# Prompt attention: how the per-pair store of the output tile is synchronised with the vector engine's normalisation

A Trainium2 kernel in raw Bass, reviewed for correctness before it was run.

## The reference

~~~python
import math
import jax, jax.numpy as jnp
from jax import lax
import numpy as np
D_MODEL = 1024
BATCH = 1
SEQ = 1024
DEPTH = 2
DEC_BATCH = 8
DEC_SEQ = 1
PAST_LEN = 2048
PAGE_SIZE = 128
HEAD_DIM = 64
CONV_WIDTH = 256
CONV_K = 3
MLA_HEADS = 8
Q_RANK = 256
KV_RANK = 128
QK_NOPE = 64
QK_ROPE = 32
V_DIM = 64
ROPE_THETA = 10000.0
Q_BLOCK = 128
MLSTM_HEADS = 4
MLSTM_DH = 64
MLSTM_WIDTH = MLSTM_HEADS * MLSTM_DH
MLSTM_CHUNK = 64
MIX_WIDTH = CONV_WIDTH + MLA_HEADS * V_DIM + MLSTM_WIDTH
N_MIX_HEADS = MIX_WIDTH // HEAD_DIM
N_IN = 3 * CONV_WIDTH + Q_RANK + KV_RANK + QK_ROPE + 4 * MLSTM_WIDTH + 2 * MLSTM_HEADS
N_GROUPS = 4
EXPERTS_PER_GROUP = 8
N_EXPERTS = N_GROUPS * EXPERTS_PER_GROUP
TOP_K = 2
D_EXPERT = 256
MOE_BLOCK = 128
D_PLE = 256
DN_ALPHA = (2 * DEPTH) ** 0.25
DN_BETA = (8 * DEPTH) ** -0.25
LN_EPS = 1e-5
RMS_EPS = 1e-6
kernel_name = "hymba_conv_mla_mlstm_hmoe_step"
def layer_norm(x, g, b):
    xf = x.astype(jnp.float32)
    mu = jnp.mean(xf, -1, keepdims=True)
    var = jnp.mean(jnp.square(xf - mu), -1, keepdims=True)
    return ((xf - mu) * lax.rsqrt(var + LN_EPS) * g + b).astype(x.dtype)
def rms_norm(x, g):
    xf = x.astype(jnp.float32)
    return (xf * lax.rsqrt(jnp.mean(xf * xf, -1, keepdims=True) + RMS_EPS) * g).astype(x.dtype)
def rope(x, pos):
    half = QK_ROPE // 2
    inv = ROPE_THETA ** (-jnp.arange(half, dtype=jnp.float32) / half)
    ang = pos.astype(jnp.float32)[:, None] * inv
    ang = ang.reshape(ang.shape[:1] + (1,) * (x.ndim - 3) + ang.shape[1:])
    cos, sin = jnp.cos(ang), jnp.sin(ang)
    xf = x.astype(jnp.float32)
    x1, x2 = xf[..., :half], xf[..., half:]
    return jnp.concatenate([x1 * cos - x2 * sin, x1 * sin + x2 * cos], -1).astype(x.dtype)
def short_conv(u, buf, w):
    L = u.shape[1]
    full = jnp.concatenate([buf.astype(u.dtype), u], axis=1)
    y = full[:, 0:L] * w[0]
    for j in range(1, CONV_K):
        y = y + full[:, j:j + L] * w[j]
    return y, full[:, L:]
def mla_prompt_attention(q_nope, q_rope, k_nope, k_rope, v):
    B, S, H, _ = q_nope.shape
    scale = (QK_NOPE + QK_ROPE) ** -0.5
    kpos = jnp.arange(S)
    def block(i):
        qs = i * Q_BLOCK
        qn = lax.dynamic_slice_in_dim(q_nope, qs, Q_BLOCK, axis=1)
        qr = lax.dynamic_slice_in_dim(q_rope, qs, Q_BLOCK, axis=1)
        s = (jnp.einsum('bqhd,bkhd->bhqk', qn, k_nope, preferred_element_type=jnp.float32)
             + jnp.einsum('bqhd,bkd->bhqk', qr, k_rope, preferred_element_type=jnp.float32)) * scale
        qpos = qs + jnp.arange(Q_BLOCK)
        s = jnp.where(kpos[None, :] <= qpos[:, None], s, -jnp.inf)
        p = jax.nn.softmax(s, axis=-1)
        return jnp.einsum('bhqk,bkhd->bqhd', p.astype(v.dtype), v)
    out = lax.map(block, jnp.arange(S // Q_BLOCK))
    return jnp.moveaxis(out, 0, 1).reshape(B, S, H, V_DIM)
def mla_sample_attention(q_nope, q_rope, ckv_all, krope_all, w_uk, w_uv, past_len):
    S = q_nope.shape[1]
    scale = (QK_NOPE + QK_ROPE) ** -0.5
    q_lat = jnp.einsum('bshd,rhd->bshr', q_nope, w_uk)
    s = (jnp.einsum('bshr,bkr->bhsk', q_lat, ckv_all, preferred_element_type=jnp.float32)
         + jnp.einsum('bshd,bkd->bhsk', q_rope, krope_all, preferred_element_type=jnp.float32)) * scale
    kpos = jnp.arange(ckv_all.shape[1])
    qpos = past_len + jnp.arange(S)
    s = jnp.where(kpos[None, :] <= qpos[:, None], s, -jnp.inf)
    p = jax.nn.softmax(s, axis=-1)
    o_lat = jnp.einsum('bhsk,bkr->bshr', p.astype(ckv_all.dtype), ckv_all)
    return jnp.einsum('bshr,rhd->bshd', o_lat, w_uv)
def mlstm_chunkwise(q, k, v, ig, lf, C0, n0, m0):
    B, L, NH, DH = q.shape
    f32 = jnp.float32
    cl = MLSTM_CHUNK if L % MLSTM_CHUNK == 0 else L
    nc = L // cl
    def to_chunks(a):
        a = a.astype(f32).reshape((B, nc, cl) + a.shape[2:])
        return jnp.moveaxis(a, (1, 3), (0, 2))
    qc, kc, vc = to_chunks(q), to_chunks(k.astype(f32) * (DH ** -0.5)), to_chunks(v)
    ic, fc = to_chunks(ig), to_chunks(lf)
    causal = jnp.tril(jnp.ones((cl, cl), bool))
    def step(carry, xs):
        C, n, m = carry
        qb, kb, vb, ib, fb = xs
        b = jnp.cumsum(fb, axis=-1)
        log_d = jnp.where(causal, b[..., :, None] - b[..., None, :] + ib[..., None, :], -jnp.inf)
        m_inter = b + m[..., None]
        m_t = jnp.maximum(m_inter, jnp.max(log_d, axis=-1))
        d = jnp.exp(log_d - m_t[..., None])
        w_inter = jnp.exp(m_inter - m_t)
        s = jnp.einsum('bhtd,bhsd->bhts', qb, kb) * d
        num = jnp.einsum('bhts,bhsv->bhtv', s, vb) + w_inter[..., None] * jnp.einsum('bhvd,bhtd->bhtv', C, qb)
        den = jnp.sum(s, -1) + w_inter * jnp.einsum('bhd,bhtd->bht', n, qb)
        h = num / jnp.maximum(jnp.abs(den), jnp.exp(-m_t))[..., None]
        m_new = m_t[..., -1]
        w_old = jnp.exp(b[..., -1] + m - m_new)
        w_s = jnp.exp(b[..., -1:] - b + ib - m_new[..., None])
        C_new = w_old[..., None, None] * C + jnp.einsum('bhs,bhsv,bhsd->bhvd', w_s, vb, kb)
        n_new = w_old[..., None] * n + jnp.einsum('bhs,bhsd->bhd', w_s, kb)
        return (C_new, n_new, m_new), h
    (C, n, m), h = lax.scan(step, (C0.astype(f32), n0.astype(f32), m0.astype(f32)), (qc, kc, vc, ic, fc))
    h = jnp.moveaxis(h, (0, 2), (1, 3)).reshape(B, L, NH, DH)
    return h, C.astype(C0.dtype), n.astype(n0.dtype), m.astype(m0.dtype)
def grouped_experts(xf, expert_idx, expert_w, e_gate, e_up, e_down):
    T, D = xf.shape
    A = T * TOP_K
    flat_e = expert_idx.reshape(A)
    flat_t = jnp.repeat(jnp.arange(T, dtype=jnp.int32), TOP_K)
    flat_w = expert_w.reshape(A)
    order = jnp.argsort(flat_e)
    se = flat_e[order]
    counts = jnp.bincount(flat_e, length=N_EXPERTS)
    padded = (counts + MOE_BLOCK - 1) // MOE_BLOCK * MOE_BLOCK
    pad_end = jnp.cumsum(padded)
    pad_start = pad_end - padded
    start = jnp.cumsum(counts) - counts
    dest = pad_start[se] + jnp.arange(A) - start[se]
    n_blocks = -(-A // MOE_BLOCK) + N_EXPERTS
    n_rows = n_blocks * MOE_BLOCK
    row_tok = jnp.full((n_rows,), T, jnp.int32).at[dest].set(flat_t[order])
    row_w = jnp.zeros((n_rows,), xf.dtype).at[dest].set(flat_w[order].astype(xf.dtype))
    blk_expert = jnp.minimum(jnp.searchsorted(pad_end, jnp.arange(n_blocks) * MOE_BLOCK, side='right'), N_EXPERTS - 1)
    x_rows = jnp.concatenate([xf, jnp.zeros((1, D), xf.dtype)], 0)[row_tok].reshape(n_blocks, MOE_BLOCK, D)
    def run(args):
        xb, e = args
        hb = jax.nn.silu(xb @ e_gate[e]) * (xb @ e_up[e])
        return hb @ e_down[e]
    y_rows = lax.map(run, (x_rows, blk_expert)).reshape(n_rows, D)
    return jax.ops.segment_sum(y_rows * row_w[:, None], row_tok, num_segments=T + 1)[:T]
def hier_moe(xf, w_group, b_group, w_expert, b_expert, e_gate, e_up, e_down):
    T = xf.shape[0]
    g_logits = (xf @ w_group).astype(jnp.float32) + b_group
    g_prob = jax.nn.softmax(g_logits, axis=-1)
    g_sel = jnp.argmax(g_logits, axis=-1)
    g_w = jnp.max(g_prob, axis=-1, keepdims=True)
    e_logits = ((xf @ w_expert).astype(jnp.float32) + b_expert).reshape(T, N_GROUPS, EXPERTS_PER_GROUP)
    e_in = e_logits[jnp.arange(T), g_sel]
    top_w, top_i = lax.top_k(jax.nn.softmax(e_in, axis=-1), TOP_K)
    top_w = top_w / jnp.sum(top_w, -1, keepdims=True) * g_w
    expert_idx = g_sel[:, None] * EXPERTS_PER_GROUP + top_i
    return grouped_experts(xf, expert_idx, top_w, e_gate, e_up, e_down)
def hybrid_layer(x, p, pos, conv_buf, C0, n0, m0, past_ckv, past_krope, lw):
    (w_in, conv_w, q_norm_g, w_uq, kv_norm_g, w_ukv, mlstm_gate_b, mix_norm_g, w_out,
     ln1_g, ln1_b, w_group, b_group, w_expert, b_expert, e_gate, e_up, e_down,
     w_pe, w_pg, ln2_g, ln2_b) = lw
    B, L, D = x.shape
    f32 = jnp.float32
    z = jnp.einsum('bld,dn->bln', x, w_in)
    sizes = [CONV_WIDTH] * 3 + [Q_RANK, KV_RANK, QK_ROPE] + [MLSTM_WIDTH] * 4 + [MLSTM_HEADS] * 2
    cuts = [int(c) for c in np.cumsum(sizes)[:-1]]
    cb, cc, ch, c_q, c_kv, k_r, mq, mk, mv, mo, mi, mf = jnp.split(z, cuts, axis=-1)
    conv_out, conv_state = short_conv(cc * ch, conv_buf, conv_w)
    y_conv = cb * conv_out
    q = jnp.einsum('blr,rn->bln', rms_norm(c_q, q_norm_g), w_uq).reshape(B, L, MLA_HEADS, QK_NOPE + QK_ROPE)
    q_nope, q_rope = q[..., :QK_NOPE], rope(q[..., QK_NOPE:], pos)
    ckv = rms_norm(c_kv, kv_norm_g)
    krope = rope(k_r, pos)
    w_kv = w_ukv.reshape(KV_RANK, MLA_HEADS, QK_NOPE + V_DIM)
    w_uk, w_uv = w_kv[..., :QK_NOPE], w_kv[..., QK_NOPE:]
    if past_ckv is None:
        k_nope = jnp.einsum('blr,rhd->blhd', ckv, w_uk)
        v = jnp.einsum('blr,rhd->blhd', ckv, w_uv)
        att = mla_prompt_attention(q_nope, q_rope, k_nope, krope, v)
    else:
        att = mla_sample_attention(q_nope, q_rope, jnp.concatenate([past_ckv, ckv], 1),
                                   jnp.concatenate([past_krope, krope], 1), w_uk, w_uv, past_ckv.shape[1])
    y_mla = att.reshape(B, L, MLA_HEADS * V_DIM)
    ig = mi.astype(f32) + mlstm_gate_b[:MLSTM_HEADS].astype(f32)
    lf = jax.nn.log_sigmoid(mf.astype(f32) + mlstm_gate_b[MLSTM_HEADS:].astype(f32))
    heads = lambda a: a.reshape(B, L, MLSTM_HEADS, MLSTM_DH)
    h_m, C1, n1, m1 = mlstm_chunkwise(heads(mq), heads(mk), heads(mv), ig, lf, C0, n0, m0)
    y_mlstm = jax.nn.sigmoid(mo) * h_m.reshape(B, L, MLSTM_WIDTH).astype(x.dtype)
    y = jnp.concatenate([y_conv, y_mla, y_mlstm], -1).reshape(B, L, N_MIX_HEADS, HEAD_DIM)
    y = rms_norm(y, mix_norm_g.reshape(N_MIX_HEADS, HEAD_DIM)).reshape(B, L, MIX_WIDTH)
    h1 = layer_norm(DN_ALPHA * x + jnp.einsum('blm,md->bld', y, w_out), ln1_g, ln1_b)
    moe = hier_moe(h1.reshape(B * L, D), w_group, b_group, w_expert, b_expert, e_gate, e_up, e_down).reshape(B, L, D)
    ple = jnp.einsum('blp,pd->bld', p, w_pe) * jax.nn.sigmoid(jnp.einsum('bld,de->ble', h1, w_pg))
    out = layer_norm(DN_ALPHA * h1 + moe + ple, ln2_g, ln2_b)
    return out, ckv, krope, conv_state, C1, n1, m1
def setup_inputs(seed: int = 0) -> dict:
    key = jax.random.key(seed)
    ks = iter(jax.random.split(key, 48))
    nrm = lambda shape, scale=1.0: scale * jax.random.normal(next(ks), shape, jnp.float32)
    gain = lambda shape: 1.0 + nrm(shape, 0.02)
    n_pages = PAST_LEN // PAGE_SIZE
    n_phys = (DEC_BATCH * n_pages * 5 + 3) // 4
    inp = {}
    inp['x_prompt'] = nrm((BATCH, SEQ, D_MODEL))
    inp['x_sample'] = nrm((DEC_BATCH, DEC_SEQ, D_MODEL))
    inp['cache_ckv'] = nrm((DEPTH, n_phys, PAGE_SIZE, KV_RANK))
    inp['cache_krope'] = nrm((DEPTH, n_phys, PAGE_SIZE, QK_ROPE))
    inp['state_conv'] = nrm((DEPTH, DEC_BATCH, CONV_K - 1, CONV_WIDTH))
    inp['state_mlstm_C'] = nrm((DEPTH, DEC_BATCH, MLSTM_HEADS, MLSTM_DH, MLSTM_DH), 0.1)
    inp['state_mlstm_n'] = nrm((DEPTH, DEC_BATCH, MLSTM_HEADS, MLSTM_DH), 0.1)
    inp['state_mlstm_m'] = nrm((DEPTH, DEC_BATCH, MLSTM_HEADS))
    perm = jax.random.permutation(next(ks), n_phys)
    inp['page_table'] = perm[:DEC_BATCH * n_pages].reshape(DEC_BATCH, n_pages).astype(jnp.int32)
    inp['p_prompt'] = nrm((DEPTH, BATCH, SEQ, D_PLE))
    inp['p_sample'] = nrm((DEPTH, DEC_BATCH, DEC_SEQ, D_PLE))
    inp['ln0_g'] = gain((D_MODEL,))
    inp['ln0_b'] = nrm((D_MODEL,), 0.02)
    inp['w_in'] = nrm((DEPTH, D_MODEL, N_IN), D_MODEL ** -0.5)
    inp['conv_w'] = nrm((DEPTH, CONV_K, CONV_WIDTH), CONV_K ** -0.5)
    inp['q_norm_g'] = gain((DEPTH, Q_RANK))
    inp['w_uq'] = nrm((DEPTH, Q_RANK, MLA_HEADS * (QK_NOPE + QK_ROPE)), Q_RANK ** -0.5)
    inp['kv_norm_g'] = gain((DEPTH, KV_RANK))
    inp['w_ukv'] = nrm((DEPTH, KV_RANK, MLA_HEADS * (QK_NOPE + V_DIM)), KV_RANK ** -0.5)
    inp['mlstm_gate_b'] = jnp.concatenate([nrm((DEPTH, MLSTM_HEADS), 0.1),
                                           jnp.linspace(3.0, 6.0, MLSTM_HEADS)[None, :] + nrm((DEPTH, MLSTM_HEADS), 0.1)], -1)
    inp['mix_norm_g'] = gain((DEPTH, MIX_WIDTH))
    inp['w_out'] = nrm((DEPTH, MIX_WIDTH, D_MODEL), MIX_WIDTH ** -0.5 * DN_BETA)
    inp['ln1_g'] = gain((DEPTH, D_MODEL))
    inp['ln1_b'] = nrm((DEPTH, D_MODEL), 0.02)
    inp['w_group'] = nrm((DEPTH, D_MODEL, N_GROUPS), D_MODEL ** -0.5)
    inp['b_group'] = nrm((DEPTH, N_GROUPS), 0.01)
    inp['w_expert'] = nrm((DEPTH, D_MODEL, N_EXPERTS), D_MODEL ** -0.5)
    inp['b_expert'] = nrm((DEPTH, N_EXPERTS), 0.01)
    inp['e_gate'] = nrm((DEPTH, N_EXPERTS, D_MODEL, D_EXPERT), D_MODEL ** -0.5)
    inp['e_up'] = nrm((DEPTH, N_EXPERTS, D_MODEL, D_EXPERT), D_MODEL ** -0.5)
    inp['e_down'] = nrm((DEPTH, N_EXPERTS, D_EXPERT, D_MODEL), D_EXPERT ** -0.5 * DN_BETA)
    inp['w_pe'] = nrm((DEPTH, D_PLE, D_MODEL), D_PLE ** -0.5 * DN_BETA)
    inp['w_pg'] = nrm((DEPTH, D_MODEL, D_MODEL), D_MODEL ** -0.5)
    inp['ln2_g'] = gain((DEPTH, D_MODEL))
    inp['ln2_b'] = nrm((DEPTH, D_MODEL), 0.02)
    return inp
def reference(x_prompt, x_sample, cache_ckv, cache_krope, state_conv, state_mlstm_C, state_mlstm_n, state_mlstm_m,
              page_table, p_prompt, p_sample, ln0_g, ln0_b, w_in, conv_w, q_norm_g, w_uq, kv_norm_g, w_ukv,
              mlstm_gate_b, mix_norm_g, w_out, ln1_g, ln1_b, w_group, b_group, w_expert, b_expert,
              e_gate, e_up, e_down, w_pe, w_pg, ln2_g, ln2_b):
    B, S, _ = x_prompt.shape
    DB, DS, _ = x_sample.shape
    dt = x_prompt.dtype
    n_pages = PAST_LEN // PAGE_SIZE
    pos_p = jnp.arange(S)
    pos_s = PAST_LEN + jnp.arange(DS)
    hp = layer_norm(x_prompt, ln0_g, ln0_b)
    hs = layer_norm(x_sample, ln0_g, ln0_b)
    st_p, st_s = [], []
    for i in range(DEPTH):
        lw = (w_in[i], conv_w[i], q_norm_g[i], w_uq[i], kv_norm_g[i], w_ukv[i], mlstm_gate_b[i], mix_norm_g[i],
              w_out[i], ln1_g[i], ln1_b[i], w_group[i], b_group[i], w_expert[i], b_expert[i], e_gate[i], e_up[i],
              e_down[i], w_pe[i], w_pg[i], ln2_g[i], ln2_b[i])
        hp, *sp = hybrid_layer(hp, p_prompt[i], pos_p,
                               jnp.zeros((B, CONV_K - 1, CONV_WIDTH), dt),
                               jnp.zeros((B, MLSTM_HEADS, MLSTM_DH, MLSTM_DH), dt),
                               jnp.zeros((B, MLSTM_HEADS, MLSTM_DH), dt),
                               jnp.zeros((B, MLSTM_HEADS), dt), None, None, lw)
        past_ckv = cache_ckv[i][page_table].reshape(DB, n_pages * PAGE_SIZE, KV_RANK)
        past_kr = cache_krope[i][page_table].reshape(DB, n_pages * PAGE_SIZE, QK_ROPE)
        hs, *ss = hybrid_layer(hs, p_sample[i], pos_s, state_conv[i], state_mlstm_C[i], state_mlstm_n[i],
                               state_mlstm_m[i], past_ckv, past_kr, lw)
        st_p.append(sp)
        st_s.append(ss)
    ckv_p, krope_p, conv_p, C_p, n_p, m_p = [jnp.stack(a) for a in zip(*st_p)]
    ckv_s, krope_s, conv_s, C_s, n_s, m_s = [jnp.stack(a) for a in zip(*st_s)]
    return (hp, hs, ckv_p, krope_p, conv_p, C_p, n_p, m_p, ckv_s, krope_s, conv_s, C_s, n_s, m_s)
_drawn_inputs = setup_inputs
def setup_inputs(seed=0):
    import zlib
    import numpy as np
    out = dict(_drawn_inputs(seed))
    spreads = {}
    factors = {'q_norm_g': 5.196,
     'kv_norm_g': 2.847,
     'mix_norm_g': 3.824,
     'b_group': 8.0,
     'b_expert': 5.776}
    for name, (base, spread) in spreads.items():
        noise = np.random.default_rng([zlib.crc32(name.encode()), seed]).standard_normal(out[name].shape)
        drawn = base * np.exp(spread * noise) if base else spread * noise
        out[name] = __import__('jax').numpy.asarray(drawn.astype(out[name].dtype))
    for name, factor in factors.items():
        out[name] = (out[name] * factor).astype(out[name].dtype)
    return out
~~~

## The kernel before

This version failed with a data race:

~~~text
RaceCondition: Single-core race (core 0)
READ(at_y) without proper synchronization with prior op WRITE(at_y) which is DVE instruction #607, but this READ is only synchronized with DVE instructions through #606. The current op is SDMA packets on HWDGE queue of Activation (qActDynamicHW) engines 0,1,2,3,4,5,6,7,8,9,10,11,12,13,14,15 (#62 on engine 0).
Prior Instruction I-4115 : DVE TensorTensor wait:S[tp_done0]>=80 out=[dt.float32@at_y_set+1408:[[2048, 128], [1, 128]]] in=[dt.float32@at_tp0_set:[[512, 128], [1, 128]], dt.float32@at_inv_set+6:[[8, 128], [1, 2], [0, 64]]] op=AluOpType.mult  update:S[copied0]++1
Current Instruction I-4414 : ACT DMACopy wait:S[y_ready]>=32 out=[dt.float32@scratch_Y_set+640:[[1024, 128], [131072, 8], [1, 128]]] in=[dt.float32@at_y_set+1024:[[2048, 128], [128, 8], [1, 128]]] queue=qActDynamicHW mode=Copy oob_is_err=True cce_op=AluOpType.bypass single_packet=False ant_dge_precooked=True  update:S[y_stored1]+=16
~~~

Parts that the change does not touch are left out, as marked.

~~~python
from contextlib import ExitStack, nullcontext
import concourse.bass as bass
from concourse import mybir
F32 = mybir.dt.float32
I32 = mybir.dt.int32
ALU = mybir.AluOpType
ACT = mybir.ActivationFunctionType
AX = mybir.AxisListType
ds = bass.ds
P = 128
D = 1024
KC = D // P
SEQ, DECB, PAST = 1024, 8, 2048
DEPTH = 2
TP = SEQ // P
NT = TP + 1
ROWS = NT * P
N_IN = 2216
PAD = 2
CONVW, QR, KVR, ROPE, NOPE, VD = 256, 256, 128, 32, 64, 64
H, QK = 8, 96
HALF = ROPE // 2
NH, DH, MW = 4, 64, 256
C_CB, C_CC, C_CH, C_Q = 0, 256, 512, 768
C_KV, C_KR = C_Q + QR, C_Q + QR + KVR
C_MQ = C_KR + ROPE
C_MK, C_MV, C_MO, C_MI = C_MQ + MW, C_MQ + 2 * MW, C_MQ + 3 * MW, C_MQ + 4 * MW
MLA_COLS = QR + KVR + ROPE
NE, NG, EPG, DE = 32, 4, 8, 256
DPLE = 256
ALPHA = (2 * DEPTH) ** 0.25
LN_EPS, RMS_EPS = 1e-5, 1e-6
SCALE = float(QK) ** -0.5
PAGES, PAGE = PAST // P, P
NEG = -1e30
BLOCKS = -(-2 * (SEQ + DECB) // P) + NE
XROWS = 2 * (SEQ + DECB) + P
# ... lines 38 to 53 left out
class Phase:
# ... lines 55 to 60 left out
    def sb(self, name, shape, dt=F32):
        return self.ctx.enter_context(self.nc.sbuf_tensor(name, shape, dt))
    def ps(self, name, shape, dt=F32):
        return self.ctx.enter_context(self.nc.psum_tensor(name, shape, dt))
    def sem(self, name):
        s = self.ctx.enter_context(self.nc.semaphore(name))
# ... lines 67 to 95 left out
LX = KVR
class PagedCache:
    COUNTS = (32, 7 * H, 5 * TP)
# ... lines 99 to 113 left out
Z_CHUNKS = [(c, min(512, N_IN - c)) for c in range(0, N_IN, 512)]
NZ = len(Z_CHUNKS)
R_SLOTS = 3
# ... lines 117 to 307 left out
def mla_prepare(nc, d, layer, ident, cache):
    with Phase(nc) as ph:
# ... lines 310 to 345 left out
        with nc.Block() as block:
# ... lines 347 to 410 left out
            def _(dve):
                NORM_STEPS, ROTATE_STEPS = 10, 7
# ... lines 413 to 453 left out
                    st.did(dve.tensor_tensor(t4[:, 1], q2, sinb, ALU.mult))
                    st.did(dve.tensor_tensor(t4[:, 2], q1, sinb, ALU.mult))
                    st.did(dve.tensor_tensor(t4[:, 3], q2, cosb, ALU.mult))
                    st.wait()
                    st.did(dve.tensor_tensor(q1, t4[:, 0], t4[:, 1], ALU.subtract))
                    st.did(dve.tensor_tensor(q2, t4[:, 2], t4[:, 3], ALU.add))
                    st.wait()
                    dve.sem_inc(q_rot, 1)
                    st.end()
                dve.sem_inc(ms_ready, 1)
                dve.sem_inc(kT_ready, 1)
                for s in range(2):
                    dve.sem_inc(c_stored[s], 16)
                dve.memset(kpad[:, :, :], 0.0).then_inc(w_split, 1)
                dve.wait_ge(g_loaded, 48)
                normalise(0, 0, 0)
                skewed_turns(dve, turn)
            @block.tensor
            def _(pe):
                def queries(t):
                    pe.wait_ge(q_rot, t + 1)
                    for n in range(2):
                        for h in range(4):
                            last = pe.transpose(qtp[n][:, h, :], q[:, 4 * n + h, :], ident[:, :])
                        last.then_inc(qt_done, 1)
                def turn(t, s, r, first, last_tile):
                    pe.wait_ge(lat_ready, t + 1)
                    for c in range(2):
                        pe.transpose(tp[:, c, :], cqn[:, c * P:(c + 1) * P], ident[:, :])
                    pe.transpose(tp[:, 2, :], ckvn[:, s, :], ident[:, :])
                    pe.transpose(tp[0:QK, 3, :], kpad[:, s, :], ident[:, :]).then_inc(tp_done, 1)
                    if not first:
                        queries(t - 1)
                    pe.wait_ge(cT_ready, t + 1)
                    for n in range(2):
                        for c in range(2):
                            last = pe.matmul(qp[n][:, :, :].rearrange("p h n -> p (h n)"), cT[:, s, c, :], wuq[:, c, 4 * QK * n:4 * QK * (n + 1)],
                                             start=(c == 0), stop=(c == 1))
                        last.then_inc(q_done, 1)
                    pe.wait_ge(kT_ready, 3 * t + 1)
                    for h in range(H):
                        last = pe.matmul(ktp[h // 4][:, h % 4, :], wuk[:, h, :], cT[:, s, 2, :], start=True, stop=True)
                    last.then_inc(kv_done, 1)
                    pe.wait_ge(v_ready, t + 1)
                    pe.matmul(vp[:, :], cT[:, s, 2, :], wuv[:, :, :].rearrange("p h n -> p (h n)"), start=True, stop=True).then_inc(kv_done, 1)
                pe.wait_ge(w_loaded, 32)
                pe.wait_ge(w_split, 3)
                skewed_turns(pe, turn)
                queries(NT - 1)
PAIRS = H // 2
AT_ORDER = [(7, 0), (6, 1), (5, 2), (4, 3)]
AT_AHEAD = 3
AT_UNITS = [(j, s, qb) for j in range(PAIRS) for turn in AT_ORDER for s in range(2) for qb in turn]
class TurnedGroups:
    def __init__(self):
        self.of_unit, self.of_output = {}, {}
        count = [0, 0]
        for n in range(len(AT_UNITS) + 2):
            if n < len(AT_UNITS):
                _, s, qb = AT_UNITS[n]
                parts = [(1, range(0, 4)), (0, range(4, qb + 1))] if qb >= 4 else [(1 - s, range(0, qb + 1))]
                self.of_unit[n] = [(e, count[e] + (0 if k == 0 or parts[0][0] != e else 1), blocks) for k, (e, blocks) in enumerate(parts)]
                for e, _ in parts:
                    count[e] += 1
            if n >= 2 and AT_UNITS[n - 2][1] == 1:
                self.of_output[n - 2] = count[0]
                count[0] += 1
def attention(nc, d, layer, ident, cache):
    units, turned = AT_UNITS, TurnedGroups()
    finished = lambda n: 0 <= n < len(units) and units[n][1] == 1
    order = {n: i for i, n in enumerate(n for n in range(len(units)) if finished(n))}
    with Phase(nc) as ph:
        qT = ph.sb("at_qT", [QK, 2, 2, SEQ])
        kT = ph.sb("at_kT", [QK, 2, 2, SEQ])
        v = ph.sb("at_v", [P, 2, TP, 2 * VD])
        mask = ph.sb("at_mask", [P, P])
        wide = [[ph.sb(f"at_{name}{s}{size}", [P, 4 * (2 - size), P]) for s in range(2)] for name in ("p", "pT") for size in range(2)]
        probs, pT = wide[0:2], wide[2:4]
        mx = ph.sb("at_mx", [P, 4])
        nmx = ph.sb("at_nmx", [P, 4])
        total = ph.sb("at_total", [P, 4])
        inv = ph.sb("at_inv", [P, 2, 2, 2])
        oT = ph.sb("at_oT", [P, 2, P])
        y = ph.sb("at_y", [P, 2, TP, 2 * VD])
        sc = [ph.ps(f"at_s{i}", [P, SEQ]) for i in range(2)] + [ph.ps("at_s2", [P, 512])]
        tp = [ph.ps(f"at_tp{i}", [P, 4, P]) for i in range(2)]
        op = ph.ps("at_o", [P, P])
        mask_loaded, loaded, y_stored = ph.sem("mask_loaded"), ph.sem2("loaded"), ph.sem2("y_stored")
        s_done, steps, mx_ready, p_ready = ph.sem("s_done"), ph.sem("steps"), ph.sem("mx_ready"), ph.sem("p_ready")
        tp_done, copied = ph.sem2("tp_done"), ph.sem2("copied")
        o_done, oT_ready, y_ready = ph.sem("o_done"), ph.sem("oT_ready"), ph.sem("y_ready")
        scores_of = lambda n: sc[2] if units[n][2] < 4 else sc[units[n][1]]
        small = lambda n: int(units[n][2] < 4)
        cw = ph.sb("cv_w", [P, CONVW, 3])
        cwr = ph.sb("cv_wr", [P, 3, CONVW])
        cch = ph.sb("cv_cch", [P, 3, 2 * CONVW])
        cb = ph.sb("cv_b", [P, CONVW])
        u = ph.sb("cv_u", [P, 3, CONVW])
        yc = ph.sb("cv_y", [P, CONVW])
        past = ph.sb("cv_past", [DECB, 2, CONVW])
        cv_w, cv_in, cv_out, cv_state = (d["sw"][n] for n in ("cv_w", "cv_in", "cv_out", "cv_state"))
        cv, paced = ph.sem("cv"), ph.sem("paced")
        with nc.Block() as block:
            @block.sync
            def _(sp):
                sp.dma_start(mask[:, :], d["c_causal"]).then_inc(mask_loaded, 16)
                for j in range(PAIRS):
                    if j >= 2:
                        sp.wait_ge(o_done, 8 * (j - 1))
                    sp.dma_start(qT[:, j % 2], d["QT"][2 * j:2 * j + 2, :, 0:SEQ].rearrange("h p n -> p h n")).then_inc(loaded[j % 2], 16)
                    sp.dma_start(kT[:, j % 2], d["KT"][2 * j:2 * j + 2, :, 0:SEQ].rearrange("h p n -> p h n")).then_inc(loaded[j % 2], 16)
                    sp.dma_start(v[:, j % 2], d["V"][0:SEQ, 2 * j * VD:(2 * j + 2) * VD].rearrange("(b p) n -> p b n", p=P)).then_inc(loaded[j % 2], 16)
                    if j:
                        cache.load(sp, d, layer, cache.COUNTS[0] + 14 * (j - 1), 14 if j < PAIRS - 1 else 28, 1)
            @block.tensor
            def _(pe):
                def scores(n):
                    j, s, qb = units[n]
                    pe.wait_ge(loaded[j % 2], 48 * (j // 2 + 1))
                    before = n - (2 if small(n) else 4)
                    if before >= 0:
                        pe.wait_ge(p_ready, before + 1)
                    keys = (qb + 1) * P
                    for c in range(0, keys, 512):
                        last = pe.matmul(scores_of(n)[:, c:min(c + 512, keys)], qT[:, j % 2, s, qb * P:(qb + 1) * P],
                                         kT[:, j % 2, s, c:min(c + 512, keys)], start=True, stop=True)
                    last.then_inc(s_done, 1)
                def transposes(n):
                    pe.wait_ge(p_ready, n + 1)
                    for e, k, blocks in turned.of_unit[n]:
                        if k:
                            pe.wait_ge(copied[e], k)
                        for kb in blocks:
                            last = pe.transpose(tp[e][:, kb % 4, :], probs[small(n)][units[n][1]][:, kb, :], ident[:, :])
                        last.then_inc(tp_done[e], 1)
                def weighted(n):
                    j, _, qb = units[n]
                    for m in (n - 2, n):
                        for e, k, _ in turned.of_unit[m]:
                            pe.wait_ge(copied[e], k + 1)
                    if order[n]:
                        pe.wait_ge(oT_ready, order[n])
                    for kb in range(qb + 1):
                        for s in range(2):
                            last = pe.matmul(op[s * VD:(s + 1) * VD, :], v[:, j % 2, kb, s * VD:(s + 1) * VD], pT[small(n)][s][:, kb, :],
                                             start=(kb == 0), stop=(kb == qb), skip_group_check=True)
                    last.then_inc(o_done, 1)
                def output_turned(n):
                    k = turned.of_output[n]
                    pe.wait_ge(oT_ready, order[n] + 1)
                    pe.wait_ge(copied[0], k)
                    pe.transpose(tp[0][:, 0, :], oT[:, order[n] % 2, :], ident[:, :]).then_inc(tp_done[0], 1)
                for n in range(AT_AHEAD):
                    scores(n)
                for n in range(len(units) + 2):
                    if n < len(units):
                        transposes(n)
                    if n + AT_AHEAD < len(units):
                        scores(n + AT_AHEAD)
                    if finished(n - 2):
                        output_turned(n - 2)
                    if finished(n - 1):
                        weighted(n - 1)
            @block.vector
            def _(dve):
                st = Steps(dve, steps, 0, 0)
                dve.wait_ge(mask_loaded, 16)
                def maximum(n):
                    qb, k = units[n][2], n % 4
                    out = scores_of(n)
                    dve.wait_ge(s_done, n + 1)
                    diag = out[:, qb * P:(qb + 1) * P]
                    st.did(dve.tensor_tensor(diag, diag, mask[:, :], ALU.add))
                    st.wait()
                    st.did(dve.tensor_reduce(mx[:, k:k + 1], out[:, 0:(qb + 1) * P], AX.X, ALU.max))
                    st.wait()
                    dve.tensor_scalar(nmx[:, k:k + 1], mx[:, k:k + 1], -SCALE, None, ALU.mult).then_inc(mx_ready, 1)
                def copies(n):
                    for e, k, blocks in turned.of_unit[n]:
                        if e == 0:
                            dve.wait_ge(tp_done[0], k + 1)
                            dve.tensor_copy(pT[small(n)][units[n][1]][:, blocks[0]:blocks[-1] + 1, :],
                                            tp[0][:, blocks[0] % 4:blocks[-1] % 4 + 1, :]).then_inc(copied[0], 1)
                def normalised(n):
                    j, _, qb = units[n]
                    if qb == AT_ORDER[0][0] and j >= 2:
                        dve.wait_ge(y_stored[j % 2], 16 * (j // 2))
                    dve.wait_ge(tp_done[0], turned.of_output[n] + 1)
                    dve.tensor_tensor(y[:, j % 2, qb, :].rearrange("p (s n) -> p s n", s=2), tp[0][:, 0, :].rearrange("p (s n) -> p s n", s=2),
                                      inv[:, n // 4 % 2, small(n), :].unsqueeze(2).broadcast_to([P, 2, VD]), ALU.mult).then_inc(copied[0], 1)
                    dve.sem_inc(y_ready, 1)
                for n in range(AT_AHEAD):
                    maximum(n)
                for n in range(len(units) + 2):
                    if n < len(units):
                        copies(n)
                        dve.wait_ge(p_ready, n + 1)
                        st.did(dve.reciprocal(inv[:, n // 4 % 2, small(n), units[n][1]:units[n][1] + 1], total[:, n % 4:n % 4 + 1]))
                        st.wait()
                    if n + AT_AHEAD < len(units):
                        maximum(n + AT_AHEAD)
                    if finished(n - 2):
                        normalised(n - 2)
            @block.scalar
            def _(act):
                def exponentials(n):
                    _, s, qb = units[n]
                    k = n % 4
                    act.wait_ge(mx_ready, n + 1)
                    act.activation(probs[small(n)][s][:, 0:qb + 1, :].rearrange("p b n -> p (b n)"), scores_of(n)[:, 0:(qb + 1) * P], ACT.Exp,
                                   bias=nmx[:, k:k + 1], scale=SCALE, accum_out=total[:, k:k + 1]).then_inc(p_ready, 1)
                def copies(n):
                    for e, k, blocks in turned.of_unit[n]:
                        if e == 1:
                            act.wait_ge(tp_done[1], k + 1)
                            act.activation(pT[small(n)][units[n][1]][:, blocks[0]:blocks[-1] + 1, :],
                                           tp[1][:, blocks[0] % 4:blocks[-1] % 4 + 1, :], ACT.Copy).then_inc(copied[1], 1)
                def output_out(n):
                    act.wait_ge(o_done, order[n] + 1)
                    act.activation(oT[:, order[n] % 2, :], op[:, :], ACT.Copy).then_inc(oT_ready, 1)
                def pair_stored(j):
                    act.wait_ge(y_ready, 8 * (j + 1))
                    act.dma_start(d["Y"][0:SEQ, CONVW + 2 * j * VD:CONVW + (2 * j + 2) * VD].rearrange("(b p) n -> p b n", p=P),
                                  y[:, j % 2]).then_inc(y_stored[j % 2], 16)
                for n in range(AT_AHEAD):
                    exponentials(n)
                for n in range(len(units) + 2):
                    if n < len(units):
                        copies(n)
                    if n + AT_AHEAD < len(units):
                        exponentials(n + AT_AHEAD)
                    if finished(n - 1):
                        output_out(n - 1)
                    if n % 16 == 2 and n > 2:
                        pair_stored(n // 16 - 1)
                pair_stored(PAIRS - 1)
                for s in range(2):
                    act.wait_ge(y_stored[s], 16 * PAIRS // 2)
            @block.gpsimd
            def _(pool):
                IN_ALL = 64 * TP + 48
                pool.dma_start(cwr[:, :, :].rearrange("p k n -> p (k n)"),
                               d["conv_w"].rearrange("l k n -> l (k n)")[ds(layer, 1), :].broadcast_to([P, 3 * CONVW])).then_inc(cv_w, 16)
                pool.wait_ge(cv_w, 16 * (layer + 1))
                pool.sem_inc(paced, 1)
                def gated(st, n):
                    for k in range(3):
                        st.did(pool.tensor_tensor(yc[0:n, :] if k == 0 else cch[0:n, k, 0:CONVW], u[0:n, k, :], cwr[0:n, k, :], ALU.mult))
                    for k in range(1, 3):
                        st.wait()
                        st.did(pool.tensor_tensor(yc[0:n, :], yc[0:n, :], cch[0:n, k, 0:CONVW], ALU.add))
                    st.wait()
                    st.did(pool.tensor_tensor(yc[0:n, :], yc[0:n, :], cb[0:n, :], ALU.mult))
                    st.wait()
                with pool.Fori(0, TP) as t:
                    st = Steps(pool, cv, t, 9)
                    for k in range(3):
                        pool.dma_start(cch[:, k, :], d["Z"][ds(t * P + k, P), C_CC:C_CC + 2 * CONVW]).then_inc(cv_in, 16)
                    pool.dma_start(cb[:, :], d["Z"][ds(PAD + t * P, P), C_CB:C_CB + CONVW]).then_inc(cv_in, 16)
                    pool.wait_ge(cv_in, IN_ALL * layer + 64 * (t + 1))
                    for k in range(3):
                        st.did(pool.tensor_tensor(u[:, k, :], cch[:, k, 0:CONVW], cch[:, k, CONVW:], ALU.mult))
                    st.wait()
                    gated(st, P)
                    st.end()
                    pool.dma_start(d["Y"][rows(t), 0:CONVW], yc[:, :]).then_inc(cv_out, 16)
                    pool.wait_ge(cv_out, 16 * (TP + 1) * layer + 16 * (t + 1))
                    pool.sem_inc(paced, 1)
                pool.dma_start(of_layer(d["conv_p"], layer), u[P - 2:P, 2, :]).then_inc(cv_state, 16)
                pool.wait_ge(cv_state, 32 * layer + 16)
                pool.sem_inc(paced, 1)
                s0 = PAD + SEQ
                pool.dma_start(cch[0:DECB, 2, :], d["Z"][s0:s0 + DECB, C_CC:C_CC + 2 * CONVW]).then_inc(cv_in, 16)
                pool.dma_start(cb[0:DECB, :], d["Z"][s0:s0 + DECB, C_CB:C_CB + CONVW]).then_inc(cv_in, 16)
                pool.dma_start(u[0:DECB, 0:2, :], of_layer(d["state_conv"], layer)).then_inc(cv_in, 16)
                pool.wait_ge(cv_in, IN_ALL * (layer + 1))
                st = Steps(pool, cv, TP, 7)
                st.base = 9 * TP
                st.did(pool.tensor_tensor(u[0:DECB, 2, :], cch[0:DECB, 2, 0:CONVW], cch[0:DECB, 2, CONVW:], ALU.mult))
                st.wait()
                gated(st, DECB)
                pool.dma_start(d["Y"][SEQ:SEQ + DECB, 0:CONVW], yc[0:DECB, :]).then_inc(cv_out, 16)
                pool.dma_start(of_layer(d["conv_s"], layer), u[0:DECB, 1:3, :]).then_inc(cv_state, 16)
                pool.wait_ge(cv_out, 16 * (TP + 1) * (layer + 1))
                pool.sem_inc(paced, 1)
                pool.wait_ge(cv_state, 32 * (layer + 1))
                pool.sem_inc(paced, 1)
VX = DH + 1
def mlstm_prompt(nc, d, layer, ident, cache, sample):
    with Phase(nc) as ph:
        gz = ph.sb("ml_gz", [P, TP, 2 * NH])
        gbias = ph.sb("ml_gbias", [P, 2 * NH])
        headrow = ph.sb("ml_headrow", [NH, NH, P])
        maskT = ph.sb("ml_maskT", [P, P])
        fw = ph.sb("ml_fw", [P, 5, TP, NH])
        gi = ph.sb("ml_gi", [NH, SEQ])
        lf = ph.sb("ml_lf", [NH, SEQ])
        w1 = ph.sb("ml_w1", [NH, SEQ])
        w2 = ph.sb("ml_w2", [NH, SEQ])
        keep = ph.sb("ml_keep", [NH, SEQ])
        m = ph.sb("ml_m", [NH, SEQ])
        b = ph.sb("ml_b", [NH, SEQ])
        mprev = ph.sb("ml_mprev", [NH, TP])
        rows4 = ph.sb("ml_rows", [NH, 4, SEQ])
        a = ph.sb("ml_a", [NH, SEQ])
        cols = ph.sb("ml_cols", [P, 4, TP, NH])
        wold = ph.sb("ml_wold", [DH, NH, TP])
        x = ph.sb("ml_x", [P, 2, 3 * MW])
        ks = ph.sb("ml_ks", [P, 2, NH, DH])
        qs = ph.sb("ml_qs", [P, 2, NH, DH])
        vx = ph.sb("ml_vx", [P, 2, NH, VX])
        vw = ph.sb("ml_vw", [P, 2, NH, VX])
# ... lines 766 to 790 left out
        d_ready, s_ready, n_done, u_done = ph.sem("d_ready"), ph.sem("s_ready"), ph.sem("n_done"), ph.sem("u_done")
        st_ready, den_ready, y_ready, so_ready = ph.sem("st_ready"), ph.sem("den_ready"), ph.sem("y_ready"), ph.sem("so_ready")
        carry_ready, so_loaded, b_done = ph.sem("carry_ready"), ph.sem("so_loaded"), ph.sem("b_done")
        final, out_done = ph.sem("final"), ph.sem("out_done")
# ... lines 795 to 800 left out
        with nc.Block() as block:
# ... lines 802 to 879 left out
            def _(dve):
# ... lines 881 to 933 left out
                AHEAD, TURN = 4, 9
# ... lines 935 to 951 left out
                def turn(t, s, r, last_chunk):
# ... lines 953 to 979 left out
                    v.wait()
                    dve.sem_inc(y_ready, 1)
                    assert v.n == TURN - (AHEAD if last_chunk else 0)
                scale(Steps(dve, v_steps, 0, AHEAD), 0, 0, 0)
# ... lines 984 to 995 left out
            def _(act):
# ... lines 997 to 1022 left out
                def turn(t, s, r, last_chunk):
# ... lines 1024 to 1026 left out
                    act.activation(den[:, :], pn[:, :, DH], ACT.Abs).then_inc(den_ready, 1)
                    act.wait_ge(y_ready, t + 1)
                    act.dma_start(d["Y"][rows(t), CONVW + H * VD:], y[:, s, :]).then_inc(y_stored[s], 16)
                ahead(0, 0)
# ... lines 1031 to 1033 left out
BHN, VG, VR = DECB * NH, 4, DH // 4
G_Q, G_K, G_N, G_I, G_F, G_M, G_BI, G_BF, G_ALL = 0, 64, 128, 192, 193, 194, 195, 196, 197
# ... lines 1036 to 1071 left out
class SampleInputs:
# ... lines 1073 to 1099 left out
    LOADS = 4 + 8
SK = PAST + P
SA_ROUNDS = [("T", i) for i in range(7)] + [("W", 0), ("T", 7), ("W", 1)]
def sample_attention(nc, d, layer, ident, cache, step, sample):
    BH = DECB * H
# ... lines 1105 to 1107 left out
    NCH = PAGES + 1
    place = {r: n for n, r in enumerate(SA_ROUNDS)}
    with Phase(nc) as ph:
        S = ph.sb("sa_S", [P, 2, SK])
# ... lines 1112 to 1130 left out
        sc_done, S_ready, steps, mx_ready, p_ready = (ph.sem(n) for n in ("sc_done", "S_ready", "steps", "mx_ready", "p_ready"))
        o_done, on_ready, oT_done, ol_ready = (ph.sem(n) for n in ("o_done", "on_ready", "oT_done", "ol_ready"))
        S_padded = ph.sem("S_padded")
        att_done, att_ready, out_done = (ph.sem(n) for n in ("att_done", "att_ready", "out_done"))
        with nc.Block() as block:
# ... lines 1136 to 1145 left out
            def _(pe):
                def turned(r):
                    kind, i = SA_ROUNDS[r]
                    g, n = divmod(i, 4)
# ... lines 1150 to 1185 left out
                def weighted(g):
# ... lines 1187 to 1191 left out
                    for k in range(NCH):
                        for j in range(4):
                            src = cn[:, :] if k == PAGES else ckv[:, (4 * g + j) * PAGES + k, :]
                            last = pe.matmul(misc[32 * j:32 * j + 32, 0:KVR], pT[:, k, 32 * j:32 * j + 32], src,
                                             start=(k == 0), stop=(k == PAGES), skip_group_check=True)
                    last.then_inc(o_done, 1)
                pe.wait_ge(sample.loaded, 16 * sample.LOADS)
                pe.wait_ge(sample.cleared, 5)
# ... lines 1200 to 1207 left out
                for n, loaded in zip(cache.COUNTS, cache.pages_loaded):
                    pe.wait_ge(loaded, 32 * n)
                turned(0)
                pe.wait_ge(q_ready, 2)
                for b in range(DECB):
# ... lines 1213 to 1217 left out
                for i in range(7):
                    if i < 6:
                        turned(place["T", i + 1])
                    else:
                        pe.wait_ge(p_ready, 1)
                        turned(place["W", 0])
                    scores(i)
                turned(place["T", 7])
                weighted(0)
                scores(7)
                pe.wait_ge(p_ready, 2)
                turned(place["W", 1])
                weighted(1)
                pe.wait_ge(on_ready, 2)
# ... lines 1232 to 1239 left out
            def _(dve):
                st = Steps(dve, steps, 0, 0)
                def copied(r):
                    kind, i = SA_ROUNDS[r]
                    for j in (0, 2):
# ... lines 1245 to 1249 left out
                        else:
                            if i:
                                dve.wait_ge(o_done, i)
                            dve.tensor_copy(pT[:, 4 * j:4 * j + 4, :], tpb[j][:, :, :]).then_inc(out_dve, 1)
                    dve.wait_ge(tp_done, 5 * r + 5)
# ... lines 1255 to 1267 left out
                def normalised(g):
                    dve.wait_ge(p_ready, g + 1)
                    st.did(dve.reciprocal(inv[:, g:g + 1], total[:, g:g + 1]))
                    st.wait()
                    dve.wait_ge(o_done, g + 1)
                    dve.tensor_scalar(on[:, g, :], misc[:, 0:KVR], inv[:, g:g + 1], None, ALU.mult).then_inc(on_ready, 1)
                dve.wait_ge(sample.loaded, 16 * sample.LOADS)
# ... lines 1275 to 1288 left out
                dve.sem_inc(q_ready, 1)
                copied(0)
                dve.wait_ge(prep, 3)
                st.did(dve.tensor_tensor(S[:, :, PAST:PAST + DECB], misc[:, 256:256 + 2 * DECB].rearrange("p (g k) -> p g k", g=2), own[:, :, :], ALU.add))
                st.wait()
                st.did(dve.tensor_reduce(mxp[:, :, 4], S[:, :, PAST:PAST + DECB], AX.X, ALU.max))
                copied(1)
                for r in range(2, 7):
                    copied(r)
                    maximum(r - 2)
                copied(place["W", 0])
                maximum(5)
                copied(place["T", 7])
                maximum(6)
                normalised(0)
                maximum(7)
                copied(place["W", 1])
                normalised(1)
                dve.wait_ge(oT_done, 1)
# ... lines 1308 to 1312 left out
            def _(act):
                def copied(r):
                    kind, i = SA_ROUNDS[r]
                    for j in (1, 3):
# ... lines 1317 to 1321 left out
                        else:
                            if i:
                                act.wait_ge(o_done, i)
                            act.activation(pT[:, 4 * j:4 * j + 4, :], tpb[j][:, :, :], ACT.Copy).then_inc(out_act, 1)
                def scores_out(i):
# ... lines 1327 to 1329 left out
                def exponentials(g):
                    act.wait_ge(mx_ready, g + 1)
                    act.activation(S[:, g, 0:PAST + DECB], S[:, g, 0:PAST + DECB], ACT.Exp, bias=nmx[:, g:g + 1], scale=SCALE,
                                   accum_out=total[:, g:g + 1]).then_inc(p_ready, 1)
                copied(0)
                copied(1)
                for r in range(2, 7):
                    copied(r)
                    scores_out(r - 2)
                    if r == 5:
                        exponentials(0)
                scores_out(5)
                copied(place["W", 0])
                scores_out(6)
                copied(place["T", 7])
                scores_out(7)
                exponentials(1)
                copied(place["W", 1])
def mlstm_sample(nc, d, layer, ident, step, out):
    g, rep, v, o, C, loaded = step.g, step.rep, step.v, step.o, step.C, step.loaded
    with Phase(nc) as ph:
        G = ph.sb("ms_G", [P, G_ALL])
        CQ = ph.sb("ms_CQ", [P, VR, DH])
        VK = ph.sb("ms_VK", [P, VR, DH])
# ... lines 1354 to 1363 left out
        with nc.Block() as block:
# ... lines 1365 to 1394 left out
            def _(dve):
# ... lines 1396 to 1399 left out
                TT, TS = dve.tensor_tensor, dve.tensor_scalar
# ... lines 1401 to 1443 left out
NR = NG + NE
ASSIGN = NT * 2
STAGES = [("A", 0)] + [st for t in range(1, NT) for st in (("A", t), ("B", t - 1))] + [("B", NT - 1)]
def output_and_route(nc, d, layer, ident, out, h1):
    w_tok, dx = d["sb_weight"], d["sb_row"]
    wout, wpg, mixg, y, y_loaded = out.wout, out.wpg, out.mixg, out.y, out.y_loaded
    with Phase(nc) as ph:
# ... lines 1451 to 1456 left out
        T = ph.sb("op_T", [P, 2, KC, P])
# ... lines 1458 to 1469 left out
        L = ph.sb("op_L", [P, NT, NR])
# ... lines 1471 to 1477 left out
        steps, sq_done, ms_ready, sd_done = (ph.sem(n) for n in ("steps", "sq_done", "ms_ready", "sd_done"))
        y_ready, tp_done, T_dve, T_act, o_done = (ph.sem(n) for n in ("y_ready", "tp_done", "T_dve", "T_act", "o_done"))
        x_ready, var_ready, xd_done = (ph.sem(n) for n in ("x_ready", "var_ready", "xd_done"))
        h1_ready, pt_done, pT_ready, g_done, e_done = (ph.sem(n) for n in ("h1_ready", "pt_done", "pT_ready", "g_done", "e_done"))
# ... lines 1482 to 1500 left out
        OH = ph.sb("ro_OH", [P, 2, NT, NE])
        OS = ph.sb("ro_OS", [P, NT, NE])
# ... lines 1503 to 1520 left out
        with nc.Block() as block:
# ... lines 1522 to 1549 left out
            def _(pe):
                def transposes(k):
                    stage, t = STAGES[k]
                    if stage == "A":
                        pe.wait_ge(y_ready, t + 1)
                    else:
                        pe.wait_ge(h1_ready, t + 1)
# ... lines 1557 to 1572 left out
                for k, (stage, t) in enumerate(STAGES):
# ... lines 1574 to 1577 left out
                    if stage == "A":
# ... lines 1579 to 1583 left out
                        for n in range(2):
                            for c in range(KC):
                                last = pe.matmul(op[n][:, :], T[:, k % 2, c, :], wout[:, c, n * 512:(n + 1) * 512], start=(c == 0), stop=(c == KC - 1))
                            last.then_inc(o_done, 1)
                    else:
                        pe.wait_ge(out.wpg_loaded, 16)
# ... lines 1590 to 1611 left out
            def _(act):
                def head_squares(t):
                    act.wait_ge(y_loaded[t % 2], 16 * (t // 2 + 1))
                    if t >= 1:
                        act.wait_ge(y_ready, t)
                    act.activation(sq[:, :], y[:, t % 2, :], ACT.Square).then_inc(sq_done, 1)
                    act.wait_ge(ms_ready, t + 1)
# ... lines 1619 to 1651 left out
            def _(dve):
                dve.wait_ge(out.mixg_loaded, 16)
                st = Steps(dve, steps, 0, 0)
                def head_norm(t):
# ... lines 1656 to 1665 left out
                    st.wait()
                    dve.tensor_tensor(y[:, s, :], y[:, s, :], mixg[:, :], ALU.mult).then_inc(y_ready, 1)
                def copy(k):
                    dve.wait_ge(tp_done, 2 * k + 1)
                    dve.tensor_copy(T[:, k % 2, 0:4, :], tp[0][:, :, :]).then_inc(T_dve, 1)
                def residual_norm(t):
# ... lines 1672 to 1674 left out
                    for n in range(2):
                        dve.wait_ge(o_done, 2 * t + n + 1)
                        dve.scalar_tensor_tensor(x[:, s, n * 512:(n + 1) * 512], x[:, s, n * 512:(n + 1) * 512], ALPHA, op[n][:, :], ALU.mult, ALU.add).then_inc(x_ready, 1)
                    dve.wait_ge(x_ready, 2 * t + 2)
# ... lines 1679 to 1720 left out
                TT = dve.tensor_tensor
# ... lines 1722 to 1797 left out
SLOTS = 4
# ... lines 1799 to 1816 left out
def experts(nc, d, layer, ident, h1):
    with Phase(nc) as ph:
# ... lines 1819 to 1838 left out
        SCATTERS = 16 * 2 * NT
        TOTAL = 2
# ... lines 1841 to 1971 left out
def decoder_trunk(nc, d):
    for name, shape in (("Z", (PAD + ROWS, N_IN)), ("XR", (XROWS, D)), ("YR", (XROWS, D)),
                        ("Y", (ROWS, D)), ("QT", (H, QK, ROWS)), ("KT", (H, QK, ROWS)), ("V", (ROWS, H * VD)),
                        ("BASE", (ROWS, D)), ("BTAB", (1, 4 * P))):
        d[name] = nc.dram_tensor(f"scratch_{name}", shape, I32 if name == "BTAB" else F32, kind="Internal").ap()
    with ExitStack() as ctx:
        ident = ctx.enter_context(nc.sbuf_tensor("ident", [P, P], F32))
        d["sb_weight"] = ctx.enter_context(nc.sbuf_tensor("route_weight", [P, 2, NT], F32))
        d["sb_row"] = ctx.enter_context(nc.sbuf_tensor("route_row", [P, 2, NT], mybir.dt.uint32))
        d["sw"] = {n: ctx.enter_context(nc.semaphore(f"sw_{n}")) for n in
# ... lines 1982 to 2008 left out
LAYERS = DEPTH
def constants():
# ... lines 2011 to 2015 left out
    return {
# ... lines 2017 to 2022 left out
        "c_idx": np.tile(np.arange(NE, dtype=np.float32), (P, 1)),
# ... lines 2024 to 2028 left out
OUTS = [("y_all", (ROWS, D)), ("ckv_all", (DEPTH, ROWS, KVR)), ("krope_all", (DEPTH, ROWS, ROPE)),
# ... lines 2030 to 2032 left out
PLAIN = ["cache_ckv", "cache_krope", "state_conv", "state_mlstm_C", "state_mlstm_n", "state_mlstm_m", "page_table",
# ... lines 2034 to 2048 left out
def kernel(**inputs):
# ... lines 2050 to 2053 left out
    d = {n: nc.dram_tensor(f"in_{n}", a.shape, mybir.dt.from_np(a.dtype), kind="ExternalInput").ap()
         for n, a in arrays.items()}
    for n, shape in OUTS:
        d[n] = nc.dram_tensor(f"out_{n}", shape, F32, kind="ExternalOutput").ap()
# ... lines 2058 to 2067 left out
~~~

## The change

The attention phase walks 64 units (head pair, head, query block), and for each finished unit the vector engine scales a transposed output into the `y` tile. The scalar engine stores one pair's half of `y` to `Y` as a single DMA. The change drops the separate `y_ready` counter. The store now waits on `copied[0]`, which the normalising instruction already increments, at the value `TurnedGroups` assigns to the pair's last output.

~~~diff
--- before.py
+++ after.py
@@ -540,9 +540,9 @@
         op = ph.ps("at_o", [P, P])
         mask_loaded, loaded, y_stored = ph.sem("mask_loaded"), ph.sem2("loaded"), ph.sem2("y_stored")
         s_done, steps, mx_ready, p_ready = ph.sem("s_done"), ph.sem("steps"), ph.sem("mx_ready"), ph.sem("p_ready")
         tp_done, copied = ph.sem2("tp_done"), ph.sem2("copied")
-        o_done, oT_ready, y_ready = ph.sem("o_done"), ph.sem("oT_ready"), ph.sem("y_ready")
+        o_done, oT_ready = ph.sem("o_done"), ph.sem("oT_ready")
         scores_of = lambda n: sc[2] if units[n][2] < 4 else sc[units[n][1]]
         small = lambda n: int(units[n][2] < 4)
         cw = ph.sb("cv_w", [P, CONVW, 3])
         cwr = ph.sb("cv_wr", [P, 3, CONVW])
@@ -640,9 +640,8 @@
                         dve.wait_ge(y_stored[j % 2], 16 * (j // 2))
                     dve.wait_ge(tp_done[0], turned.of_output[n] + 1)
                     dve.tensor_tensor(y[:, j % 2, qb, :].rearrange("p (s n) -> p s n", s=2), tp[0][:, 0, :].rearrange("p (s n) -> p s n", s=2),
                                       inv[:, n // 4 % 2, small(n), :].unsqueeze(2).broadcast_to([P, 2, VD]), ALU.mult).then_inc(copied[0], 1)
-                    dve.sem_inc(y_ready, 1)
                 for n in range(AT_AHEAD):
                     maximum(n)
                 for n in range(len(units) + 2):
                     if n < len(units):
@@ -671,9 +670,9 @@
                 def output_out(n):
                     act.wait_ge(o_done, order[n] + 1)
                     act.activation(oT[:, order[n] % 2, :], op[:, :], ACT.Copy).then_inc(oT_ready, 1)
                 def pair_stored(j):
-                    act.wait_ge(y_ready, 8 * (j + 1))
+                    act.wait_ge(copied[0], turned.of_output[16 * j + 15] + 1)
                     act.dma_start(d["Y"][0:SEQ, CONVW + 2 * j * VD:CONVW + (2 * j + 2) * VD].rearrange("(b p) n -> p b n", p=P),
                                   y[:, j % 2]).then_inc(y_stored[j % 2], 16)
                 for n in range(AT_AHEAD):
                     exponentials(n)
~~~

## The check

The check is the build for the chip, then a run in the instruction-level simulator with its race detector on. The run must end, and the outputs must be finite and agree with the reference within bounds. The ways it can end:

A. it passes
B. a data race: two accesses to the same memory (SBUF, PSUM or DRAM) that nothing orders, a PSUM bank conflict among them
C. a semaphore race: a wait that different increments can meet, or an increment or clear that is not ordered with a wait and can change what the wait sees
D. deadlock or hang: instructions wait on each other for ever, whether the build finds the cycle, the simulator stops, or the run times out
E. NaN or inf turns up in an output or on the way
F. wrong values: finite, but they differ from the reference by more than the check allows
G. a read of memory that was never written or still holds another tile's data, or an access out of bounds
H. the build refuses the kernel: no space, an operand or instruction that the hardware rules do not allow, or a check of the builder such as low-precision accumulation
I. the chip stops the program with an error

## The review, before the run

**The changed wait.** Previously `dve.sem_inc(y_ready, 1)` stood alone behind the `tensor_tensor` that writes `y`. The Trainium skill's PSUM page says an increment carried by a sequencer instruction does not signal that earlier engine work completed, whereas one attached to the producing instruction does. Now the store waits on `copied[0]`, which that `tensor_tensor` raises itself through `.then_inc(copied[0], 1)`.

**Is the number right?** Only the vector engine raises `copied[0]`, from `copies` (groups with `e == 0`) and from `normalised`. `TurnedGroups` counts unit n first and output n-2 second, and the vector loop runs `copies(n)` then `normalised(n - 2)`, so the orders agree.
- Per pair there are 8 groups from `qb >= 4`, 4 from `qb < 4` with s = 1, and 8 outputs. That is 20 per pair and 80 in all.
- The last unit of pair j is 16j+15, with s = 1 and qb = 3, so `of_output` has the key.
- Pair 0: at n = 17 there are 12 own groups, 1 from unit 16 (unit 17 goes to `tp[1]`) and 7 earlier outputs. So k = 20 and the wait is 21.
- Pairs 1 and 2 wait for 41 and 61.
- Pair 3 has k = 79 and waits for 80, the same value as `tp_done0 >= 80` on the write in the race report.

All eight writes of a pair come no later than that instruction on one in-order engine, so the wait covers the whole half tile.

**Deadlock.** `pair_stored(0)` runs at scalar trip 18 and needs `normalised(15)` from vector trip 17. That needs `output_turned(15)` on PE trip 17, which needs `output_out(15)` from scalar trip 16. The other operations ahead of `normalised(15)` need exponentials only up to unit 17, already issued. The final store needs `output_out(63)`, issued at scalar trip 64. No cycle.

**Reuse of `y`.** Pairs 2 and 3 wait `y_stored[j % 2] >= 16` before their first write, which is the qb = 7, s = 1 unit. The closing waits ask for 32 on each semaphore, and two DMAs raise each. The two stores on one semaphore never overlap.

**Other buffers in the phase, checked:**
- Scores: large units reuse `sc[s]` after 4 units and small ones `sc[2]` after 2; `before` and `p_ready` match.
- `probs`: `scores(n)` follows `transposes(n-3)` on PE, so `exponentials(n)` cannot overtake the readers of unit n-4.
- `pT`: `weighted(n)` precedes `transposes(n+2)` on PE, and the next copy waits for those transposes.
- `tp[0]`, `tp[1]`: every group waits for the preceding copy through `copied[e] >= k`.
- `op`: the next accumulation waits `oT_ready`. The two heads use partitions 0-63 and 64-127, separate quadrants, so their start flags do not clash.
- `oT`: two slots, and the reader of order i-2 is ahead of `weighted` of order i on PE.
- `total`, `nmx`: four columns, protected by `p_ready` and the vector order. `inv` alternates by `n // 4 % 2`, with `st.wait()` after each reciprocal.
- `qT`, `kT`, `v`: reloads wait `o_done >= 8(j-1)`, and loads count 48 per use.

**Leftovers.** No `y_ready` reference remains in `attention`; the one in `mlstm_prompt` is declared there, and its visible `sem_inc` follows `v.wait()`. Removing a semaphore adds no resource pressure. The extra waiter on `copied[0]` does not change its value. Shapes, dtypes and numerics are untouched.

**Least trusted.** The phases that run after attention are mostly omitted, and the earlier run stopped before reaching them. A standalone `sem_inc` without a preceding wait could hide there, for instance ahead of `q_ready` in `sample_attention`, whose preceding lines are not shown. Nothing visible shows one.

A 0.83, B 0.07, C 0.02, D 0.02, E 0.01, F 0.03, G 0.01, H 0.01, I 0.00

Forecast: A

## The result

The version passed the check. It also gave the right result on a Trainium2 chip.

## Why

**What the earlier run decides.** The report names a write at `at_y_set+1408` and a read starting at `at_y_set+1024`. With 1024 elements per half and 128 per block, the write is block 3 of half 1. Its wait, `tp_done0` at 80, makes it the output with group number 79, the last of pair 3. The read goes to `scratch_Y_set+640`, which is 256 + 6·64, so it is pair 3's store. That store waited for `y_ready` at 32 and was ordered only through DVE #606, while the write is #607. The separate `dve.sem_inc(y_ready, 1)` therefore did not stand for completion of the `tensor_tensor` before it. This matches the Trainium skill's PSUM page, which asks for the increment to sit on the producing instruction.

**The wait that replaced it.** The store now waits at `act.wait_ge(copied[0], turned.of_output[16 * j + 15] + 1)`. The write itself ends in `.then_inc(copied[0], 1)`, so the last value needed comes from the instruction whose data is read. The values are 21, 41, 61 and 80. `TurnedGroups` gives 20 increments per pair: 8 from large units, 4 from small units with s = 1, and 8 outputs. Pairs 0 to 2 include one group of the next pair's first unit, because outputs run two trips behind: `copies(16)` stands in vector trip 16 and `normalised(15)` in trip 17. Pair 3 has no next pair and ends at 80.

The number identifies one instruction only because a single engine raises `copied[0]`. Scalar copies raise `copied[1]`. The seven earlier writes of the pair precede the last one on the vector engine's in-order queue.

**Why pairs 0 to 2 were less exposed.** In code order, the vector engine runs `normalised(15)` at the end of trip 17 and `maximum(21)` in trip 18. The scalar engine runs `exponentials(21)` in trip 18, before `pair_stored(0)`. It waits for `mx_ready` at 22, raised by an instruction that follows the write on the vector queue. Pairs 1 and 2 repeat this 16 and 32 trips later. The final `pair_stored(PAIRS - 1)` comes after the loop, when no maxima remain, so it had only `y_ready`. That agrees with the pair in the report.

**Small slips that would break it (not run).**
- Without `+ 1`, the last store would wait for 79 and miss exactly the last write again.
- With `16 * j + 14`, the wait would name the qb = 4 output and leave the qb = 3 write of the last store uncovered.
- Had the scalar engine also raised `copied[0]`, a count would no longer name one vector instruction.
- Numbering outputs ahead of unit n in `TurnedGroups` would leave the store's four values as they are, since units 17, 33 and 49 have no `e == 0` group, but it would exchange other numbers, such as those of unit 4's group and unit 2's output. The tensor engine would then wait in `transposes(4)` for an output that it turns only afterwards.

**Reuse and progress.** Pairs 2 and 3 wait for `y_stored[j % 2]` at 16 before their first write at qb = 7, so a store in flight is not overwritten. The last store does not starve. `output_out(63)` stands at scalar trip 64, ahead of the store. The tensor engine's `output_turned(63)` and the vector engine's `normalised(63)` stand at trip 65 of their loops, and neither waits for that store.

**Not settled.** The passing run shows that the phases left out are also free of detected races, but not why. No run isolates the `mx_ready` cover for pairs 0 to 2. The skill page shows the dispatch-versus-completion rule on a `nop` and lists semaphore operations among the same sequencer-only instructions; the report fits that rule for `sem_inc` and does not measure how wide the window is on hardware.

## On a chip

This version also gave the right result on a Trainium2 chip, but one right run on either side does not show that every timing is safe. What covers the other timings is the code, where the increment sits on the write itself, and the skill's PSUM page, which says engine-attached updates fire on completion. How often the earlier `sem_inc` form would have gone wrong on a chip was not run.

## The review in hindsight

The forecast was right. The deciding step was counting `copied[0]` to 21, 41, 61 and 80 and matching the last against the `tp_done0` wait of 80 in the race report. That tied the new wait to the exact instruction the old run had flagged. Checking that only the vector engine raises the semaphore made the count meaningful.

One step was thinner than it could have been. The review treated all four stores alike and did not ask why only pair 3 was reported. The scalar loop answers it: `exponentials(n + AT_AHEAD)` stands before `pair_stored`, and its `mx_ready` wait already covered the first three pairs. The same fact would have closed the deadlock question for those pairs at once, since the new wait is already met when the scalar engine reaches it. The conclusion is unaffected.

## What to carry to other kernels

When a consumer reads what an engine instruction wrote, put the increment on that instruction, or wait for its completion before a separate increment. When a wait moves to a semaphore that also counts other work, list every increment in issue order, confirm that only one set of increments can meet the wait (here one in-order engine makes them all), and compute the target for the first and the last trip. Look hardest at a final trip issued after a loop, because waits that happened to cover the earlier trips may no longer be there.
